# A change to a kernel

A Trainium2 kernel in raw Bass for eight cores. Each change is traced through the code before it is run; then its result is given, and at the end why.

## The inputs

From the reference program:

~~~python
D_MODEL = 1024
BATCH = 1
SEQ = 512
DEPTH = 1
DEC_BATCH = 1
DEC_SEQ = 32
PAST_LEN = 512
CHUNK = 64
EPS = 1e-6
GLA_HEADS = 4
GLA_DK = 128
GLA_DV = 256
GLA_RANK = 16
GLA_TAU = 16.0
SWA_HEADS = 16
SWA_KV_HEADS = 2
SWA_HD = 64
SWA_GROUP = SWA_HEADS // SWA_KV_HEADS
WINDOW = 128
WIN_CHUNKS = WINDOW // CHUNK
D_FF = 2816
GLA_QK_W = GLA_HEADS * GLA_DK
GLA_V_W = GLA_HEADS * GLA_DV
SWA_Q_W = SWA_HEADS * SWA_HD
SWA_KV_W = SWA_KV_HEADS * SWA_HD
SPLITS = (GLA_QK_W, GLA_QK_W, GLA_V_W, GLA_V_W, GLA_RANK,
          SWA_Q_W, SWA_KV_W, SWA_KV_W, D_MODEL, D_MODEL)
IN_W = sum(SPLITS)
kernel_name = "hybrid_gla_swa_macaron_stream_step"
_drawn_inputs = setup_inputs
def setup_inputs(seed: int = 0) -> dict:
    key = jax.random.key(seed)
    ks = jax.random.split(key, 24)
    f32 = jnp.float32
    def nrm(k, shape, scale):
        return jax.random.normal(k, shape, f32) * scale
    L = DEPTH
    return {
        "x_prompt": nrm(ks[0], (BATCH, SEQ, D_MODEL), 1.0),
        "x_sample": nrm(ks[1], (DEC_BATCH, DEC_SEQ, D_MODEL), 1.0),
        "state_gla": nrm(ks[2], (L, DEC_BATCH, GLA_HEADS, GLA_DK, GLA_DV), 1.0),
        "cache_swa_k": nrm(ks[3], (L, DEC_BATCH, WINDOW, SWA_KV_HEADS, SWA_HD), 1.0),
        "cache_swa_v": nrm(ks[4], (L, DEC_BATCH, WINDOW, SWA_KV_HEADS, SWA_HD), 1.0),
        "norm_ffn1": 1.0 + nrm(ks[5], (L, D_MODEL), 0.02),
        "w_ffn1_in": nrm(ks[6], (L, D_MODEL, 2 * D_FF), D_MODEL ** -0.5),
        "w_ffn1_out": nrm(ks[7], (L, D_FF, D_MODEL), D_FF ** -0.5),
        "norm_mix": 1.0 + nrm(ks[8], (L, D_MODEL), 0.02),
        "w_in": nrm(ks[9], (L, D_MODEL, IN_W), D_MODEL ** -0.5),
        "w_gla_gate_up": nrm(ks[10], (L, GLA_RANK, GLA_QK_W), GLA_RANK ** -0.5),
        "b_gla_gate": nrm(ks[11], (L, GLA_QK_W), 0.1),
        "gla_norm": 1.0 + nrm(ks[12], (L, GLA_DV), 0.02),
        "swa_sinks": nrm(ks[13], (L, SWA_HEADS), 0.5),
        "w_branch_gla": nrm(ks[14], (L, GLA_V_W, D_MODEL), GLA_V_W ** -0.5),
        "w_branch_swa": nrm(ks[15], (L, SWA_Q_W, D_MODEL), SWA_Q_W ** -0.5),
        "w_out": nrm(ks[16], (L, D_MODEL, D_MODEL), D_MODEL ** -0.5),
        "norm_ffn2": 1.0 + nrm(ks[17], (L, D_MODEL), 0.02),
        "w_ffn2_in": nrm(ks[18], (L, D_MODEL, 2 * D_FF), D_MODEL ** -0.5),
        "w_ffn2_out": nrm(ks[19], (L, D_FF, D_MODEL), D_FF ** -0.5),
        "norm_final": 1.0 + nrm(ks[20], (D_MODEL,), 0.02),
    }
def setup_inputs(seed=0):
    import zlib
    import numpy as np
    out = dict(_drawn_inputs(seed))
    spreads = {}
    factors = {'norm_ffn1': 4.602,
     'gla_norm': 53.244,
     'swa_sinks': 200.0,
     'norm_ffn2': 20.745,
     'norm_final': 25.809,
     'w_branch_swa': 20.127}
    for name, (base, spread) in spreads.items():
        noise = np.random.default_rng([zlib.crc32(name.encode()), seed]).standard_normal(out[name].shape)
        drawn = base * np.exp(spread * noise) if base else spread * noise
        out[name] = __import__('jax').numpy.asarray(drawn.astype(out[name].dtype))
    for name, factor in factors.items():
        out[name] = (out[name] * factor).astype(out[name].dtype)
    return out
~~~

## The kernel

This version passes the check below. Parts that the changes do not touch are left out, as marked.

~~~python
from contextlib import ExitStack
import concourse.bass as bass
from concourse import mybir
import numpy as np
ALU = mybir.AluOpType
ACT = mybir.ActivationFunctionType
F32 = mybir.dt.float32
F32R = mybir.dt.float32r
AX_X = mybir.AxisListType.X
NCORES = 8
P = 128
D = 1024
KD = D // P
NP, NS = 512, 32
T = NP
OWN = NP // NCORES
PRE = T - OWN
NO = OWN + NS
DFF = 2816
KF = DFF // P
EPS = 1e-6
GH, GDK, GDV, GRANK = 4, 128, 256, 16
GTAU = 16.0
SH, SKV, SHD, WIN = 16, 2, 64, 128
SG = SH // SKV
KEYS_O, KEYS_S = WIN + OWN, WIN + NS
# ... lines 27 to 30 left out
NT = T // P
# ... lines 32 to 37 left out
K_WIN = K_LM + NLV * (NO // 2)
# ... lines 39 to 45 left out
STEPS_O, STEPS_S = SG // 2, 2
NSTEP = STEPS_O + STEPS_S
NG = G_SINK + 2 * NSTEP
FO_SPLIT = ((0, 8), (8, 7), (15, 7))
UC = KD * P
BC = 512
KT_UNIT = UC // BC
NB = D // BC
HB = BC // 2
# ... lines 55 to 91 left out
def program_order():
    steps, unit, block = [], 0, 0
    def add(kind, name, n_units=0):
# ... lines 95 to 114 left out
    for kind, name in MIX_ORDER:
# ... lines 116 to 137 left out
STEPS, N_UNITS = program_order()
# ... lines 139 to 159 left out
    bank, before, last, count = [], [], {}, [0, 0]
# ... lines 161 to 168 left out
BANK, BEFORE = bank_order()
# ... lines 170 to 191 left out
RAW_SLOT = slots({0: RAW, **dict(zip(U_GROW, RAW_GROWN))})
PART_SLOT = slots({0: WPARTS, U_LATE: WPARTS_LATE}, NATIVE)
# ... lines 194 to 207 left out
def build(nc, a, outs):
    (x_in, w_f1i, w_f1o, w_mix, w_f2, table, vectors, state_in, cache_kT, cache_vT, cache_v, rows_gla,
         rows_fin) = a
    o_y, o_state, o_kp, o_vp, o_ks, o_vs = outs
    with ExitStack() as ctx:
        def sem(name):
            return ctx.enter_context(nc.semaphore(name))
# ... lines 215 to 217 left out
            def place(self, name, shape, dt=F32):
                size = (int(np.prod(shape[1:])) * 4 + 31) // 32 * 32
                assert self.at + size <= self.end, (name, self.at + size - self.end)
                t = nc.alloc_sbuf_tensor_at(name, shape, dt, offset=self.at)
                self.at += size
                return t
# ... lines 224 to 240 left out
        xt = whole.place("xt", [NO, D])
        state = whole.place("state", [P, GH, GDV])
        gup = whole.place("gup", [3 * 2 * GRANK, GH * GDK], F32R)
        small = whole.place("small", [P, 88])
# ... lines 245 to 247 left out
        X, XSIZE = whole.at, KD * T * 4
# ... lines 249 to 264 left out
        gv = r.place("gv", [P, 2, NT, GDV])
# ... lines 266 to 269 left out
        kdT = r.place("kdT", [P, GH, NT, P])
# ... lines 271 to 273 left out
        LATE2 = r.at
        kst_o = r.place("kst_o", [P, SKV, KEYS_O])
        kst_s = r.place("kst_s", [P, SKV, KEYS_S])
        vkeys = r.place("vkeys", [P, 3, P])
# ... lines 278 to 285 stand in the diff
        bo = r.place("bo", [P, GH, NO])
        osum = r.place("osum", [P, KD, NO])
        OSHL = r.at
        osHL = r.place("osHL", [P, KD, 2, NO], F32R)
        gA = r.place("gA", [NO, D])
        gB = r.place("gB", [NO, D])
# ... lines 292 to 294 left out
        ob = instead(OB, "ob", [NO, GH, GDV])
# ... lines 296 to 318 left out
        fin_row = r.place("fin_row", [NO, D])
        r = Region(SQS, 2 * T * 4)
        gla_row = r.place("gla_row", [NO, GDV])
        junk = r.place("junk", [NO, BC])
        qtok = junk
        hidt = Region(FP, 2 * T * 4).place("hidt", [NO, 2, HB])
        hid2 = Region(HID2, HID + HIDSIZE - HID2).place("hid2", [P, KF, 2, NO], F32R)
        ident, ones = tab[:, K_ID:K_ID + P], tab[:, K_ONE:K_ONE + P]
        eps, one = tab[:, K_EPS:K_EPS + 1], tab[:, K_1:K_1 + 1]
        win_mask = tab[:, K_WIN:K_WIN + KEYS_O]
# ... lines 329 to 337 stand in the diff
        s_const = sem("s_const")
        s_vec = sem("s_vec")
        s_x = [sem(f"s_x{i}") for i in range(KD // 2)]
        s_raw = [sem(f"s_raw{i}") for i in range(RAW + sum(RAW_GROWN))]
# ... lines 342 to 344 left out
        s_unit = sem("s_unit")
# ... lines 346 to 350 left out
        s_fin_row = sem("s_fin_row")
        s_h = sem("s_h")
        s_high = sem("s_high")
        s_state = sem("s_state")
        s_warm = sem("s_warm")
        s_sq = sem("s_sq")
        s_nrm = sem("s_nrm")
# ... lines 358 to 363 stand in the diff
        s_tanh = sem("s_tanh")
        s_hid = sem("s_hid")
        s_hO = sem("s_hO")
        s_mixin = sem("s_mixin")
# ... lines 368 to 376 left out
        s_gx = sem("s_gx")
        s_A = sem("s_A")
        s_srs = sem("s_srs")
# ... lines 380 to 391 stand in the diff
        def arrived(u):
            s, _, turn = RAW_SLOT[u]
            return s_raw[s], 16 * turn
        def parts(u):
            return wH[PART_SLOT[u][0]], wL[PART_SLOT[u][0]]
        def emptied(kind, name, blocks=1):
            return s_free, BLOCK_OF[kind, name] + blocks
        attention = [(kind, name) for kind, name, units, _ in STEPS if not units and kind not in NO_BLOCK]
        def filled(kind, name):
            if (kind, name) in UNITS_OF:
                return s_unit, UNITS_OF[kind, name][-1] + 1
            return s_att, attention.index((kind, name)) + 1
# ... lines 404 to 411 left out
        def gate_raw(u):
            r = raw[RAW_SLOT[u][0]][:, 0:KD * GRANK].rearrange("p (k r) -> p k r", k=KD)
            return r.unsqueeze(2).broadcast_to([P, KD, 3, GRANK])
        def gate_up_raw(u):
            return raw[RAW_SLOT[u][0]][0:3 * 2 * GRANK, KD * GRANK:KD * GRANK + GH * GDK]
        def halves(x, f, late):
            return x.rearrange("p h (a t f) -> p h a t f", t=2, f=f)[:, :, :, late, :]
        def level_tokens(f):
# ... lines 420 to 428 stand in the diff
            def load(u):
                s, prev, _ = RAW_SLOT[u]
                n = unit_cols(u)
# ... lines 432 to 441 left out
                if prev in NATIVE:
                    sp.wait_ge(s_unit, prev + 1)
                elif prev is not None:
                    sp.wait_ge(*parted(prev))
                elif s >= RAW:
                    grown = [i for i in range(len(RAW_GROWN)) if s >= RAW + sum(RAW_GROWN[:i])][-1]
                    sp.wait_ge(*emptied(*FREED_BY[grown], 2 if FREED_BY[grown][0] in TWO_BLOCKS else 1))
                sp.dma_start(raw[s][:, 0:n], src).then_inc(s_raw[s], 16)
            sp.dma_start(vec[:, :], vectors).then_inc(s_vec, 16)
            load(0)
            load(1)
            for i in range(2, KD // 2):
# ... lines 454 to 462 stand in the diff
            for u in range(N_UNITS):
                if u == U_MIX:
                    gate = gate_columns(parts(u)[0], u)
                    pool.wait_ge(s_wH, SPLIT_RANK[u])
                    pool.tensor_tensor(gate[:, :, :, 1], gate_raw(u), gate[:, :, :, 0].bitcast(F32), ALU.subtract
                                       ).then_inc(s_gate_low, 1)
                    pool.wait_ge(s_gate_low, 1)
                    pool.tensor_tensor(gup[:, :], gate_up_raw(u), gup[:, :].bitcast(F32), ALU.subtract
                                       ).then_inc(s_low_pool, 1)
                elif low_on_pool(u) and u not in NATIVE:
                    n = unit_cols(u)
                    high, low = parts(u)
                    pool.wait_ge(s_wH, SPLIT_RANK[u])
                    pool.tensor_tensor(low[:, 0:n], raw[RAW_SLOT[u][0]][:, 0:n], high[:, 0:n].bitcast(F32),
                                       ALU.subtract).then_inc(s_low_pool, 1)
        @block.tensor
        def _(pe):
            def mm(out, lhsT, rhs, start=True, stop=True):
                return pe.matmul(out, lhsT, rhs, start=start, stop=stop, skip_group_check=True)
# ... lines 482 to 485 left out
            def three(out, u, c, xH, xL, start, stop):
                high, low = (w[:, c * P:(c + 1) * P] for w in parts(u))
# ... lines 488 to 490 left out
            def full_block(b, units, xH, xL, split=((0, KD),), ready=None):
                out = bank_free(b)
                last = split[-1][0] + split[-1][1]
                for u, (k0, n) in zip(units, split):
                    pe.wait_ge(*parted(u))
                    for k in range(k0, k0 + n):
                        if ready is not None:
                            pe.wait_ge(ready[0], ready[1] + k + 1)
                        m = three(out[:, :], u, k - k0, xH[:, k], xL[:, k], k == 0, k == last - 1)
                    m.then_inc(s_unit, 1)
            def window_block(b, u):
                out = bank_free(b)
                pe.wait_ge(*parted(u))
                for k in range(KD):
                    m = three(out[:, S0:T], u, k, hH[:, k, S0:T], hL[:, k, S0:T], k == 0, k == KD - 1)
                m.then_inc(s_unit, 1)
            def own_part(b, u, part, last, xHL, k0, ready):
                out = bank_free(b) if part == 0 else banks[BANK[b]]
                high, low = parts(u)
                pe.wait_ge(*parted(u))
                if ready is not None:
                    pe.wait_ge(*ready)
                for i in range(KT_UNIT):
                    k, cols = k0 + i, slice(i * BC, (i + 1) * BC)
                    mm(out[0:NO, :], xHL[:, k, 0], high[:, cols], start=(part == 0 and i == 0), stop=False)
# ... lines 516 to 521 stand in the diff
                if ready is not None:
                    pe.wait_ge(*ready)
                for i in range(KT_UNIT):
                    m = mm(out[0:NO, :], x[:, k0 + i], raw[RAW_SLOT[u][0]][:, i * BC:(i + 1) * BC], start=False,
                           stop=(last and i == KT_UNIT - 1))
                m.then_inc(s_unit, 1)
            def features(b, x, tiles):
                out = bank_free(b)
                for i, c in enumerate(tiles):
                    m = pe.transpose(out[:, i * NO:(i + 1) * NO], x[:, c * P:(c + 1) * P], ident[0:NO, 0:NO])
                m.then_inc(s_att, 1)
            def norm(n):
                pe.wait_ge(s_acc, (KD - 1) * (n + 1))
                if n:
                    pe.wait_ge(s_rstd, n)
                mm(norm_bank[:, :], ones, sqsum[:, :]).then_inc(s_nrm, 1)
            def first_blocks():
# ... lines 539 to 541 left out
                def low_of_x(k):
                    pe.wait_ge(s_h, k + 1)
                    for u in range(2):
                        m = mm(banks[u][:, :], parts(u)[0][:, k * P:(k + 1) * P], hL[:, k], start=False,
                               stop=(k == KD - 1))
                        if k == KD - 1:
                            m.then_inc(s_unit, 1)
                def low_of_w(u, k):
                    if k == 0:
                        pe.wait_ge(*parted(u))
# ... lines 552 to 569 left out
            for kind, name, units, b in STEPS:
# ... lines 571 to 582 left out
                elif kind == "GLR":
                    out = bank_free(b)
                    u, rows = units[0], 3 * 2 * GRANK
                    pe.wait_ge(*parted(u))
# ... lines 587 to 591 left out
                    m.then_inc(s_unit, 1)
# ... lines 593 to 597 left out
                elif kind in PARTED:
                    part, last = name[1], name[1] == PARTS[kind] - 1
                    half = min(part * NB // (KD // KT_UNIT), NB - 1)
                    k0 = part * KT_UNIT
                    x, x32, ready = {
                        "BS": (osHL, osum, (s_os, 1)),
                        "BG": (ogHL, og32, emptied("OG", half)),
                        "WO": (mHL, m32, emptied("MT", half)),
                        "F2I": (hO, osum, (s_xt, half + 1)),
                        "F2O": (hid2, None, emptied("HT", part)),
                    }.get(kind, (hO, hO32, (s_hO, 1)))
                    if kind in ("BG", "WO"):
                        k0 = part // 2 * KT_UNIT
                    if units[0] in NATIVE:
# ... lines 612 to 617 stand in the diff
                    pe.wait_ge(s_xf, 1)
                    out = bank_free(b)
                    for i in range(BC // P):
                        m = pe.transpose(out[0:NO, i * P:(i + 1) * P], xf[:, name * (BC // P) + i], ident)
                    m.then_inc(s_att, 1)
                elif kind == "QT":
                    pe.wait_ge(*emptied("SQ", name))
                    features(b, qtok, range(BC // P))
                elif kind == "GT":
                    pe.wait_ge(*emptied("GQ", 0))
# ... lines 628 to 634 left out
                elif kind == "XT":
                    pe.wait_ge(*emptied("WO", name))
                    features(b, xt, range(4 * name, 4 * name + 4))
                elif kind == "HT":
                    pe.wait_ge(*emptied("F2I", name))
                    features(b, hidt[:, name % 2], range(HB // P))
                elif kind == "VK":
                    pe.wait_ge(*emptied("SV", 0))
# ... lines 643 to 646 left out
                elif kind == "LG":
                    pe.wait_ge(*emptied("GLR", 0))
                    mm(bank_free(b)[:, :], gup[:, name * P:(name + 1) * P], glr[:, :]).then_inc(s_att, 1)
# ... lines 650 to 656 left out
                elif kind == "VT":
                    pe.wait_ge(*emptied("GV", name))
                    out = bank_free(b)
                    for t in range(NT):
                        n = min(P, PRE - t * P)
                        pe.transpose(out[0:n, t * P:(t + 1) * P], vtmp[:, name % 2, t * P:t * P + n], ident)
                    out = bank_free(b + 1)
                    pe.transpose(out[0:NO, 0:P], vtmp[:, name % 2, T:T + NO], ident).then_inc(s_att, 1)
                elif kind == "PS":
                    pe.wait_ge(*emptied("PT", name))
# ... lines 667 to 673 stand in the diff
                    keys, _ = attention_shape(name)
                    if name < STEPS_O:
                        q, k = qo[:, 2 * name:2 * name + 2, :], kst_o
                        pe.wait_ge(*emptied("QT", name // 2))
                    else:
                        q, k = qs[:, 4 * (name - STEPS_O):4 * (name - STEPS_O) + 4, :], kst_s
                        pe.wait_ge(*emptied("QT", name - STEPS_O))
                    pe.wait_ge(s_kst, 1)
                    mm(bank_free(b)[:, 0:SKV * keys], q.rearrange("p j t -> p (j t)"),
                       k[:, :, :].rearrange("p g k -> p (g k)")).then_inc(s_att, 1)
                elif kind == "PR":
                    keys, rest = attention_shape(name)
                    pe.wait_ge(s_pr, name + 1)
                    out = bank_free(b)
                    for g in range(SKV):
                        for i, n in enumerate((WIN, rest)):
                            m = pe.transpose(out[0:n, (2 * g + i) * P:(2 * g + i + 1) * P],
# ... lines 691 to 704 stand in the diff
                    pe.transpose(bank_free(b)[:, 0:P], otok[:, :], ident).then_inc(s_att, 1)
                elif kind == "DG":
                    pe.wait_ge(s_gx, 1)
                    out = bank_free(b)
                    for h in range(GH):
                        m = mm(out[0:NO, h * NO:(h + 1) * NO], kg[:, h], qg[:, h])
# ... lines 711 to 723 left out
                elif kind == "OX":
                    pe.wait_ge(s_A, name + 1)
                    pe.wait_ge(*emptied("KT", 0))
                    pe.wait_ge(*emptied("VT", 2 * name + 1, 2))
                    pe.wait_ge(*emptied("PS", name))
# ... lines 729 to 733 left out
                    mm(out[:, 0:GDV], kdTo[0:NO, name], v).then_inc(s_att, 1)
        @block.scalar
        def _(act):
            links = 0
            def link(ins):
                nonlocal links
                links += 1
                ins.then_inc(s_act, 1)
                act.wait_ge(s_act, links)
            def split(u):
                if u in NATIVE:
                    return
                s, prev, _ = PART_SLOT[u]
                n = unit_cols(u)
                act.wait_ge(*arrived(u))
                if prev is not None:
                    act.wait_ge(s_unit, prev + 1)
                elif s >= WPARTS:
                    act.wait_ge(s_unit, U_LAST_FULL + 1)
                if u == U_MIX:
                    act.activation(gate_columns(wH[s], u)[:, :, :, 0], gate_raw(u), ACT.Copy)
                    rows = slice(2 * 2 * GRANK, 3 * 2 * GRANK)
                    act.wait_ge(s_gate_zero, 1)
                    act.activation(gup[rows, :], gate_up_raw(u)[rows], ACT.Copy).then_inc(s_wH, 1)
                    return
                act.activation(wH[s][:, 0:n], raw[RAW_SLOT[u][0]][:, 0:n], ACT.Copy).then_inc(s_wH, 1)
            def square(n, k):
# ... lines 761 to 770 stand in the diff
                act.activation(rstd[:, :], rstd[:, :], ACT.Exp, scale=-0.5).then_inc(s_rstd, 1)
            for i in range(2):
                act.dma_start(xT[:, 2 * i:2 * i + 2, :], x_in[:, 2 * i:2 * i + 2, :]).then_inc(s_x[i], 16)
            act.preload_act_table_set("natural_log_exp_and_others")
            split(0)
            act.wait_ge(s_vec, 16)
            for k in range(KD):
                act.wait_ge(s_x[k // 2], 16)
                act.activation(hH[:, k], xT[:, k], ACT.Copy, scale=vec[:, G_FFN1 + k:G_FFN1 + k + 1]
# ... lines 780 to 788 left out
            for kind, name, units, b in STEPS:
                for u in units:
                    for v in SPLITS_AT[u]:
                        split(v)
                if kind == "F1I" and name[1] == 0:
                    act.wait_ge(*emptied(kind, name))
                    act.activation(ft[:, :], fg[:, :], ACT.Tanh, scale=0.5).then_inc(s_tanh, 1)
                elif kind == "F1O":
                    if name == 0:
                        act.preload_act_table_set("natural_log_exp_and_others")
# ... lines 799 to 804 stand in the diff
                                   ).then_inc(s_xsq, 1)
                    act.wait_ge(s_xsq, (0 if kind == "WO" else NB) + name[0] + 1)
                elif kind == "F2I" and name[1] == PARTS[kind] - 1:
                    if name[0]:
                        act.wait_ge(*emptied("F2I", name[0] - 1))
                    act.wait_ge(s_half, 1)
                    act.wait_ge(*filled("F2I", name[0]))
                    act.activation(ft[0:NO, 0:HB], banks[BANK[b]][0:NO, 0:HB], ACT.Tanh, scale=rs_half
                                   ).then_inc(s_tanh, 1)
                    if name[0] == NF2 - 1:
                        act.preload_act_table_set("natural_log_exp_and_others")
                elif kind == "NM":
                    if name == 0:
# ... lines 818 to 825 stand in the diff
                    all_rstd(1)
                    act.wait_ge(s_unit, U_MIX)
                    act.dma_start(cvc[:, :], cache_v).then_inc(s_mixin, 16)
                    act.dma_start(state[:, :, :], state_in).then_inc(s_state, 16)
                    for g in range(SKV):
# ... lines 831 to 838 stand in the diff
                        act.dma_start(out_p, new[:, KEYS_O - WIN:KEYS_O]).then_inc(s_out, 16)
                        act.dma_start(out_s[:, WIN - NS:WIN], new[:, KEYS_O:NWIN]).then_inc(s_out, 16)
                        act.dma_start(out_s[:, 0:WIN - NS], src[:, NS:WIN]).then_inc(s_out, 16)
                elif kind == "SP":
                    act.wait_ge(*emptied("LG", name))
                    la = la2[name % 2]
                    link(act.activation(la1[:, :], la[:, :], ACT.Abs))
                    link(act.activation(la1[:, :], la1[:, :], ACT.Exp, scale=-1.0))
                    act.activation(la1[:, :], la1[:, :], ACT.Ln, bias=one).then_inc(s_sp, 1)
                elif kind == "DE":
                    act.wait_ge(s_gb, name + 1)
                    act.activation(kdec[:, name % 2, 0:PRE], gb[:, name % 2, 0:PRE], ACT.Exp, scale=-1.0 / GTAU,
                                   bias=nb[:, name:name + 1]).then_inc(s_kde, 1)
                elif kind == "GE":
                    act.wait_ge(s_gd, 1)
                    act.activation(lev[:, :, :, :], lev[:, :, :, :], ACT.Exp, scale=1.0 / GTAU)
                    act.activation(qeb[:, :, :], bo[:, :, :], ACT.Exp, scale=1.0 / GTAU)
                    act.activation(kdo[:, :, :], kdo[:, :, :], ACT.Exp, scale=1.0 / GTAU).then_inc(s_ge, 1)
                elif kind == "EX":
                    keys, _ = attention_shape(name)
                    act.wait_ge(s_nm, name + 1)
                    if name >= 2:
# ... lines 861 to 872 stand in the diff
                elif kind == "GN":
                    link(act.activation(sln[0:NO], ssq[0:NO], ACT.Ln, scale=1.0 / GDV, bias=eps[0:NO]))
                    act.activation(srs[0:NO], sln[0:NO], ACT.Exp, scale=-0.5).then_inc(s_srs, 1)
                    act.wait_ge(*emptied("OX", GH - 1, 2))
                    act.dma_start(o_state, state[:, :, :]).then_inc(s_out, 16)
                    act.dma_start(fin_row[:, :], rows_fin).then_inc(s_fin_row, 16)
                elif kind == "TH":
                    gate, src, dst = (("GR", go, tgo), ("GB", gB, gB), ("GA", gA, gA))[name]
                    act.wait_ge(*emptied(gate, NB - 1))
                    act.activation(dst[:, :], src[:, :], ACT.Tanh, scale=0.5).then_inc(s_gate, 1)
# ... lines 883 to 885 left out
        def _(dve):
            links = 0
            def link(ins):
                nonlocal links
                links += 1
                ins.then_inc(s_dve, 1)
                dve.wait_ge(s_dve, links)
            def empty(ins, b):
                ins.then_inc(s_free, 1)
                dve.wait_ge(s_free, b + 1)
            def copy(dst, src):
                return dve.tensor_scalar(dst, src, 1.0, None, ALU.mult)
            def low(u):
# ... lines 899 to 901 left out
                high, part = parts(u)
# ... lines 903 to 905 left out
            def split_in(k, gain):
                g = vec[:, gain + k:gain + k + 1]
                link(dve.tensor_scalar(hH[:, k], xT[:, k], g, None, ALU.mult))
                dve.scalar_tensor_tensor(out=hL[:, k], in0=xT[:, k], scalar=g, in1=hH[:, k].bitcast(F32),
                                         op0=ALU.mult, op1=ALU.subtract).then_inc(s_h, 1)
            def add_squares(n, k):
                dve.wait_ge(s_sq, KD * n + k + 1)
                dve.tensor_tensor(sqsum[:, :], sqsum[:, :], sqs[:, k % 2, :], ALU.add).then_inc(s_acc, 1)
# ... lines 914 to 924 left out
            def all_parts(xHL, signal):
                link(copy(xHL[:, :, 0], osum[:, :, :]))
                dve.tensor_tensor(xHL[:, :, 1], osum[:, :, :], xHL[:, :, 0].bitcast(F32), ALU.subtract
                                  ).then_inc(signal, 1)
# ... lines 929 to 938 left out
            low(0)
            for k in range(KD):
                if k == 1:
                    low(1)
                dve.wait_ge(s_high, k + 1)
                dve.scalar_tensor_tensor(out=hL[:, k], in0=xT[:, k], scalar=vec[:, G_FFN1 + k:G_FFN1 + k + 1],
                                         in1=hH[:, k].bitcast(F32), op0=ALU.mult, op1=ALU.subtract
# ... lines 946 to 951 stand in the diff
                    for v in LOWS_AT[u]:
                        low(v)
                if kind in PARTED:
                    if name[1] < PARTS[kind] - 1:
                        continue
                    name = name[0]
                    cols = slice(name * BC, (name + 1) * BC)
                if kind == "F2I" and name == 0:
                    dve.wait_ge(s_rstd, 3)
                    dve.tensor_tensor(rs_2, rs, rs, ALU.mult)
                    dve.tensor_scalar(rs_half, rs, 0.5, None, ALU.mult).then_inc(s_half, 1)
                    dve.wait_ge(s_half, 1)
                if kind == "NM":
                    if name == 0:
                        dve.wait_ge(s_rstd, 1)
                    elif name == 1:
                        add_squares(1, KD - 1)
                        dve.tensor_copy(xf[:, :, 0:OWN], xT[:, :, PRE:T])
                        dve.tensor_copy(xf[:, :, OWN:NO], xT[:, :, S0:W0]).then_inc(s_xf, 1)
# ... lines 971 to 977 stand in the diff
                        link(dve.tensor_tensor(osum[:, :, :], osum[:, :, :], vec[:, G_MIX:G_MIX + KD].unsqueeze(2)
                                               .broadcast_to([P, KD, NO]), ALU.mult))
                        for q in range(NB):
                            k = slice(2 * q * KT_UNIT, (2 * q + 1) * KT_UNIT)
                            k32 = slice((2 * q + 1) * KT_UNIT, (2 * q + 2) * KT_UNIT)
                            link(copy(hO[:, k, 0], osum[:, k]))
                            dve.tensor_tensor(hO[:, k, 1], osum[:, k], hO[:, k, 0].bitcast(F32), ALU.subtract)
# ... lines 985 to 1000 stand in the diff
                    dve.wait_ge(*filled(kind, name))
                if kind == "F1I":
                    j, up = name
                    if not up:
                        empty(dve.tensor_tensor(fg[:, :], out[:, :], rstd[:, :], ALU.mult), b)
                    else:
                        empty(dve.tensor_tensor(fp[:, :], out[:, :], rstd[:, :], ALU.mult), b)
                        dve.wait_ge(s_tanh, j + 1)
                        link(dve.scalar_tensor_tensor(out=fs[:, :], in0=ft[:, :], scalar=1.0, in1=fg[:, :],
                                                      op0=ALU.add, op1=ALU.mult))
# ... lines 1011 to 1067 left out
                elif kind == "GK":
                    dve.tensor_tensor(gk[:, name % 2], out[:, :], rstd[:, :], ALU.mult)
                    dve.tensor_tensor(kg[:, name, 0:OWN], out[:, PRE:T], rstd[:, PRE:T], ALU.mult)
                    empty(dve.tensor_tensor(kg[:, name, OWN:NO], out[:, S0:W0], rstd[:, S0:W0], ALU.mult), b)
                elif kind == "GV":
                    v = vtmp[:, name % 2]
                    dve.tensor_tensor(v[:, 0:T], out[:, :], rstd[:, :], ALU.mult)
                    dve.tensor_tensor(v[:, T:T + OWN], out[:, PRE:T], rstd[:, PRE:T], ALU.mult)
                    empty(dve.tensor_tensor(v[:, T + OWN:T + NO], out[:, S0:W0], rstd[:, S0:W0], ALU.mult), b)
                elif kind in ("SQ", "GQ"):
# ... lines 1078 to 1086 stand in the diff
                elif kind in ("GR", "GA", "GB"):
                    empty(copy({"GR": go, "GA": gA, "GB": gB}[kind][:, cols], out[0:NO, :]), b)
                elif kind == "BS":
                    dve.wait_ge(s_gate, 2)
                    empty(dve.scalar_tensor_tensor(out=mB[:, cols], in0=gB[:, cols], scalar=1.0, in1=out[0:NO, :],
                                                   op0=ALU.add, op1=ALU.mult), b)
                elif kind == "BG":
                    dve.wait_ge(s_gate, 3)
                    empty(dve.scalar_tensor_tensor(out=fs[0:NO, :], in0=gA[:, cols], scalar=1.0, in1=out[0:NO, :],
                                                   op0=ALU.add, op1=ALU.mult), b)
                    dve.tensor_tensor(mB[:, cols], fs[0:NO, :], mB[:, cols], ALU.add).then_inc(s_m, 1)
                    dve.wait_ge(s_m, name + 1)
# ... lines 1099 to 1109 stand in the diff
                    link(dve.scalar_tensor_tensor(out=la[:, :], in0=la[:, :], scalar=0.0, in1=la1[:, :],
                                                  op0=ALU.min, op1=ALU.subtract))
                    link(dve.tensor_tensor_scan(gb[:, name % 2], tab[:, K_RST:K_RST + T], la[:, :], 0.0, ALU.mult,
                                                ALU.add))
                    dve.tensor_scalar(nb[:, name:name + 1], gb[:, name % 2, PRE - 1:PRE], 1.0 / GTAU, None, ALU.mult)
                    gather(bo[:, name], gb[:, name % 2]).then_inc(s_gb, 1)
                elif kind == "KD":
                    dve.wait_ge(s_kde, name + 1)
                    dve.tensor_tensor(kdec[:, name % 2, 0:PRE], kdec[:, name % 2, 0:PRE], gk[:, name % 2, 0:PRE],
# ... lines 1119 to 1127 left out
                elif kind == "VT":
                    c = slice(name % 2 * P, (name % 2 + 1) * P)
                    n = PRE - (NT - 1) * P
                    dve.tensor_copy(gv[:, name // 2 % 2, 0:NT - 1, c],
                                    out[:, 0:(NT - 1) * P].rearrange("p (t d) -> p t d", d=P))
                    empty(dve.tensor_copy(gv[0:n, name // 2 % 2, NT - 1, c], out[0:n, (NT - 1) * P:NT * P]), b)
                    empty(dve.tensor_copy(gvo[0:NO, name * P:(name + 1) * P], banks[BANK[b + 1]][0:NO, 0:P]), b + 1)
                elif kind == "PS":
                    dve.wait_ge(s_state, 16)
                    empty(dve.scalar_tensor_tensor(out=state[:, name], in0=state[:, name],
                                                   scalar=tab[:, K_FIRST:K_FIRST + 1], in1=out[:, 0:GDV],
                                                   op0=ALU.mult, op1=ALU.add), b)
# ... lines 1140 to 1157 stand in the diff
                    dve.tensor_copy(pts[:, name % 2, :, 0, :], turned[:, :, 0, :])
# ... lines 1159 to 1165 stand in the diff
                elif kind == "OT":
                    if name < STEPS_O:
                        dst, t = osum[:, 2 * name:2 * name + 2, 0:OWN], OWN
                    else:
                        s = name - STEPS_O
                        dst, t = osum[:, 4 * s:4 * s + 4, OWN:NO], NS
                    empty(copy(dst, out[:, 0:P].rearrange("p (j t) -> p j t", t=t)), b)
                    if name == NSTEP - 1:
# ... lines 1174 to 1243 left out
def core_table(core):
# ... lines 1245 to 1254 left out
    kept = (np.arange(P) >= OWN) == (core == 0)
# ... lines 1256 to 1265 left out
def mixing_units(w_in, w_bgla, w_bswa, w_out, gate_up):
# ... lines 1267 to 1274 left out
    units = []
    for name in MIX_UNITS:
        kind = name[:2]
        if kind == "GL":
            units.append(gate)
        elif kind in first:
# ... lines 1281 to 1290 left out
def ffn2_units(w_in, w_out):
    units = []
# ... lines 1293 to 1298 left out
def vector_columns(norm_ffn1, norm_mix, norm_ffn2, b_gate, sinks):
    cols = [v.reshape(-1, P).T for v in (norm_ffn1, norm_mix, norm_ffn2, b_gate)]
# ... lines 1301 to 1304 left out
    return np.concatenate(cols, axis=1)
_OUTS = [(NO, D), (P, GH, GDV), (P, WIN), (P, WIN), (P, WIN), (P, WIN)]
def kernel(x_prompt, x_sample, state_gla, cache_swa_k, cache_swa_v, norm_ffn1, w_ffn1_in, w_ffn1_out, norm_mix, w_in,
# ... lines 1308 to 1330 left out
    for core in range(NCORES):
# ... lines 1332 to 1340 left out
    outs = [nc.dram_tensor(f"out_{i}", shape, F32, kind="ExternalOutput").ap() for i, shape in enumerate(_OUTS)]
# ... lines 1342 to 1353 left out
~~~

## The check

Each version is built for the chip and then run in the instruction-level simulator with its race detector on. The run must end, and the outputs must be finite and agree with the reference within bounds. A version can fail by a data race, a semaphore race, a deadlock, NaN or inf, wrong values, a read of memory that it has not written, or a refusal by the build. The simulator fills memory that was never written with NaN and refuses most reads of bytes that still belong to an earlier tile.

## Change 1, to the kernel above

~~~diff
--- before.py
+++ after.py
@@ -278,8 +278,8 @@
         cvc = r.place("cvc", [P, P])
         qo = r.place("qo", [P, SG, OWN])
         qs = r.place("qs", [P, SG, NS])
-        smax = r.place("smax", [P, 2, SKV * (KEYS_O + 1)])
-        probs = r.place("probs", [P, 2, SKV, KEYS_O + 1])
+        smax = r.place("smax", [P, 2, SKV * KEYS_O])
+        probs = r.place("probs", [P, 2, SKV, KEYS_O])
         pts = r.place("pts", [P, 2, SKV, 2, P])
         qg = r.place("qg", [P, GH, NO])
         kg = r.place("kg", [P, GH, NO])
@@ -329,9 +329,9 @@
         eL, ssq, sln, srs = (small[:, 4 * i:4 * i + 4] for i in range(4))
         nb = small[:, 20:24]
         xsq, rs, rs_half, rs_2 = (small[0:NO, c:c + n] for c, n in ((80, 2), (82, 1), (83, 1), (84, 1)))
-        xsum = small[0:NO, 85:86]
-        rden = small[:, 28:30]
-        top, den = (small[:, 30 + 2 * NSTEP * i:30 + 2 * NSTEP * (i + 1)] for i in range(2))
+        xsum, xsq_last, mean_first = (small[0:NO, c:c + 1] for c in (85, 86, 87))
+        mx, rden = small[:, 26:28], small[:, 28:30]
+        nmax, esum, den, negsink = (small[:, 30 + 2 * NSTEP * i:30 + 2 * NSTEP * (i + 1)] for i in range(4))
         sink = vec[:, G_SINK:G_SINK + 2 * NSTEP]
         banks = [ctx.enter_context(nc.psum_tensor(f"bank{i}", [P, 512], F32)) for i in range(RING + OWN_BANKS)]
         norm_bank = ctx.enter_context(nc.psum_tensor("norm_bank", [P, 512], F32))
@@ -358,6 +358,9 @@
         s_acc = sem("s_acc")
         s_xsq = sem("s_xsq")
         s_xsum = sem("s_xsum")
+        s_cols = sem("s_cols")
+        s_first_cols = sem("s_first_cols")
+        s_scaled = sem("s_scaled")
         s_half = sem("s_half")
         s_xf = sem("s_xf")
         s_rstd = sem("s_rstd")
@@ -380,12 +383,12 @@
         s_obn = sem("s_obn")
         s_gate = sem("s_gate")
         s_nm = sem("s_nm")
-        s_sink = sem("s_sink")
         s_pr = sem("s_pr")
         s_m = sem("s_m")
         s_xt = sem("s_xt")
         s_os = sem("s_os")
         s_y = sem("s_y")
+        s_y_last = sem("s_y_last")
         s_out = sem("s_out")
         def parted(u):
             return (s_low_pool if low_on_pool(u) else s_low_dve), LOW_RANK[u]
@@ -420,9 +423,6 @@
             return OWN if f == OWN // 2 else NO
         def attention_shape(s):
             return (KEYS_O, OWN) if s < STEPS_O else (KEYS_S, NS)
-        def logits(s):
-            keys, _ = attention_shape(s)
-            return smax[:, s % 2, 0:SKV * (keys + 1)].rearrange("p (g k) -> p g k", g=SKV)
         block = ctx.enter_context(nc.Block())
         @block.sync
         def _(sp):
@@ -454,9 +454,8 @@
                 sp.dma_start(xT[:, 2 * i:2 * i + 2, :], x_in[:, 2 * i:2 * i + 2, :]).then_inc(s_x[i], 16)
             for u in range(2, N_UNITS):
                 load(u)
-            for q in range(NB):
-                sp.wait_ge(s_y, q + 1)
-                sp.dma_start(o_y[:, q * BC:(q + 1) * BC], xt[:, q * BC:(q + 1) * BC]).then_inc(s_out, 16)
+            sp.wait_ge(s_y_last, 1)
+            sp.dma_start(o_y[:, BC:D], fin_row[:, BC:D]).then_inc(s_out, 16)
             sp.wait_ge(s_out, 16 * (7 + NB))
         @block.gpsimd
         def _(pool):
@@ -516,6 +515,18 @@
                     mm(out[0:NO, :], xHL[:, k, 1], high[:, cols], start=False, stop=False)
                     m = mm(out[0:NO, :], xHL[:, k, 0], low[:, cols], start=False, stop=(last and i == KT_UNIT - 1))
                 m.then_inc(s_unit, 1)
+            def last_part(b, u, xHL, k0, ready):
+                high, low = parts(u)
+                pe.wait_ge(*parted(u))
+                pe.wait_ge(*ready)
+                for half, (out, signal) in enumerate(((banks[BANK[b]], s_cols), (norm_bank, s_unit))):
+                    to = slice(0, HB)
+                    for i in range(KT_UNIT):
+                        cols = slice(i * BC + half * HB, i * BC + (half + 1) * HB)
+                        mm(out[0:NO, to], xHL[:, k0 + i, 0], high[:, cols], start=(half == 1 and i == 0), stop=False)
+                        mm(out[0:NO, to], xHL[:, k0 + i, 1], high[:, cols], start=False, stop=False)
+                        m = mm(out[0:NO, to], xHL[:, k0 + i, 0], low[:, cols], start=False, stop=(i == KT_UNIT - 1))
+                    m.then_inc(signal, 1)
             def native_part(b, u, last, x, k0, ready):
                 out = banks[BANK[b]]
                 pe.wait_ge(*arrived(u))
@@ -612,6 +623,8 @@
                         if kind not in ("BS", "F2I"):
                             k0 = part // 2 * KT_UNIT
                         native_part(b, units[0], last, x32, k0, ready)
+                    elif units[0] == N_UNITS - 1:
+                        last_part(b, units[0], x, k0, ready)
                     else:
                         own_part(b, units[0], part, last, x, k0, ready)
                 elif kind == "XI":
@@ -667,7 +680,8 @@
                     pe.wait_ge(*emptied("VT", 2 * name + 1, 2))
                     out = bank_free(b)
                     for t in range(NT):
-                        m = mm(out[:, 0:GDV], kdT[:, name, t, :], gv[:, name % 2, t, :], start=(t == 0),
+                        n = min(P, PRE - t * P)
+                        m = mm(out[:, 0:GDV], kdT[0:n, name, t, :], gv[0:n, name % 2, t, :], start=(t == 0),
                                stop=(t == NT - 1))
                     m.then_inc(s_att, 1)
                 elif kind == "SC":
@@ -691,14 +705,15 @@
                                              probs[:, name % 2, g, i * WIN:i * WIN + n], ident)
                     m.then_inc(s_att, 1)
                 elif kind == "AV":
+                    keys, rest = attention_shape(name)
                     pe.wait_ge(*emptied("PR", name))
                     pe.wait_ge(*emptied("VK", 0))
                     v = (vkeys[:, 0], vkeys[:, 1]) if name < STEPS_O else (cvc, vkeys[:, 2])
                     out = bank_free(b)
                     for g in range(SKV):
-                        for i in range(2):
-                            m = mm(out[:, g * SHD:(g + 1) * SHD], pts[:, name % 2, g, i, :],
-                                   v[i][:, g * SHD:(g + 1) * SHD], start=(i == 0), stop=(i == 1))
+                        for i, n in enumerate((WIN, rest)):
+                            m = mm(out[:, g * SHD:(g + 1) * SHD], pts[0:n, name % 2, g, i, :],
+                                   v[i][0:n, g * SHD:(g + 1) * SHD], start=(i == 0), stop=(i == 1))
                     m.then_inc(s_att, 1)
                 elif kind == "OT":
                     pe.wait_ge(*emptied("AV", name))
@@ -761,10 +776,6 @@
                 if k >= 3:
                     act.wait_ge(s_acc, (KD - 1) * n + k - 2)
                 act.activation(sqs[:, k % 2, :] if k else sqsum[:, :], xT[:, k], ACT.Square).then_inc(s_sq, 1)
-            def sink_logits(s):
-                keys, _ = attention_shape(s)
-                return act.activation(logits(s)[:, :, keys:keys + 1], sink[:, 2 * s:2 * s + 2].unsqueeze(2), ACT.Copy,
-                                      scale=-1.0)
             def all_rstd(n):
                 act.wait_ge(s_nrm, n + 1)
                 link(act.activation(rstd[:, :], norm_bank[:, :], ACT.Ln, scale=1.0 / D, bias=eps))
@@ -799,6 +810,13 @@
                     act.wait_ge(*emptied(kind, name))
                     square(1, name)
                 elif kind in ("WO", "F2O") and name[1] == PARTS[kind] - 1:
+                    if name[0] and kind == "F2O":
+                        act.wait_ge(s_first_cols, 1)
+                        act.activation(junk[:, 0:HB], xt[:, BC:BC + HB], ACT.Square, accum_out=xsq[:, 1:2]
+                                       ).then_inc(s_xsq, 1)
+                        act.wait_ge(*emptied(kind, name[0]))
+                        link(act.activation(junk[:, HB:BC], xt[:, BC + HB:D], ACT.Square, accum_out=xsq_last))
+                        continue
                     act.wait_ge(*emptied(kind, name[0]))
                     cols = slice(name[0] * BC, (name[0] + 1) * BC)
                     act.activation(junk[:, :], xt[:, cols], ACT.Square, accum_out=xsq[:, name[0]:name[0] + 1]
@@ -818,8 +836,17 @@
                         all_rstd(name)
                     elif name > 1:
                         act.wait_ge(s_xsum, name - 1)
-                        link(act.activation(rs, xsum, ACT.Ln, scale=1.0 / D, bias=eps[0:NO]))
+                        if name == 2:
+                            link(act.activation(rs, xsum, ACT.Ln, scale=1.0 / D, bias=eps[0:NO]))
+                        else:
+                            link(act.activation(rs, xsq_last, ACT.Ln, scale=1.0 / D, bias=mean_first))
                         act.activation(rs, rs, ACT.Exp, scale=-0.5).then_inc(s_rstd, 1)
+                        if name == 3:
+                            act.wait_ge(s_scaled, 1)
+                            act.wait_ge(s_rstd, 4)
+                            act.activation(fin_row[:, 0:BC], fin_row[:, 0:BC], ACT.Copy, scale=rs).then_inc(s_y, 1)
+                            act.wait_ge(s_y, 1)
+                            act.dma_start(o_y[:, 0:BC], fin_row[:, 0:BC]).then_inc(s_out, 16)
                         if name == 2:
                             act.preload_act_table_set("exp_and_others")
                 elif kind == "RS":
@@ -831,8 +858,6 @@
                         rows = slice(g * SHD, (g + 1) * SHD)
                         act.dma_start(kst_s[rows, g, 0:WIN], cache_kT[rows, :]).then_inc(s_mixin, 16)
                     act.dma_start(gla_row[:, :], rows_gla).then_inc(s_gla_row, 16)
-                    for step in range(2):
-                        sink_logits(step).then_inc(s_sink, 1)
                 elif kind == "VK":
                     act.wait_ge(*emptied("SV", 0))
                     for new, src, out_p, out_s in ((kT, cache_kT, o_kp, o_ks), (vw, cache_vT, o_vp, o_vs)):
@@ -861,12 +886,10 @@
                         act.wait_ge(*filled("PR", name - 2))
                     for g in range(SKV):
                         c = 2 * name + g
-                        m = act.activation(probs[:, name % 2, g, 0:keys + 1], logits(name)[:, g], ACT.Exp, scale=-1.0,
-                                           bias=top[:, c:c + 1], accum_out=den[:, c:c + 1])
-                    if name + 2 < NSTEP:
-                        link(m)
-                        m = sink_logits(name + 2)
-                    m.then_inc(s_pr, 1)
+                        act.activation(probs[:, name % 2, g, 0:keys], smax[:, name % 2, g * keys:(g + 1) * keys],
+                                       ACT.Exp, scale=SHD ** -0.5, bias=nmax[:, c:c + 1], accum_out=den[:, c:c + 1])
+                    c = slice(2 * name, 2 * name + 2)
+                    act.activation(esum[:, c], esum[:, c], ACT.Exp).then_inc(s_pr, 1)
                 elif kind == "OQ":
                     act.wait_ge(*emptied("OX", name))
                     link(act.activation(junk[:, 0:GDV], ob[:, name], ACT.Square, accum_out=ssq[0:NO, name:name + 1]))
@@ -946,6 +969,7 @@
                                          ).then_inc(s_h, 1)
             for k in range(1, KD):
                 add_squares(0, k)
+            link(dve.tensor_scalar(negsink, sink, -1.0, None, ALU.mult))
             dve.wait_ge(s_const, 16)
             for kind, name, units, b in STEPS:
                 for u in units:
@@ -971,7 +995,6 @@
                         for k in (kst_o, kst_s):
                             dve.memset(k[0:SHD, 1, :], 0.0)
                             dve.memset(k[SHD:P, 0, :], 0.0)
-                        dve.memset(vkeys[:, 1:3, :], 0.0)
                         dve.wait_ge(s_rstd, 2)
                         normed(slice(0, OWN), slice(PRE, T))
                         link(normed(slice(OWN, NO), slice(S0, W0)))
@@ -985,16 +1008,28 @@
                             m = dve.tensor_copy(hO32[:, q * KT_UNIT:(q + 1) * KT_UNIT], osum[:, k32])
                         m.then_inc(s_hO, 1)
                         link(dve.memset(lev[:, 0, :, OWN:NO], MASKED))
+                    elif name == 2:
+                        dve.wait_ge(s_xsq, NB)
+                        dve.tensor_tensor(xsum, xsq[:, 0:1], xsq[:, 1:2], ALU.add).then_inc(s_xsum, 1)
                     else:
-                        dve.wait_ge(s_xsq, NB * (name - 1))
-                        dve.tensor_tensor(xsum, xsq[:, 0:1], xsq[:, 1:2], ALU.add).then_inc(s_xsum, 1)
-                    if name == 3:
                         dve.wait_ge(s_rstd, 4)
-                        dve.wait_ge(s_fin_row, 16)
-                        for q in range(NB):
-                            c = slice(q * BC, (q + 1) * BC)
-                            dve.scalar_tensor_tensor(out=xt[:, c], in0=xt[:, c], scalar=rs, in1=fin_row[:, c],
-                                                     op0=ALU.mult, op1=ALU.mult).then_inc(s_y, 1)
+                        dve.tensor_scalar(fin_row[:, BC:D], fin_row[:, BC:D], rs, None, ALU.mult).then_inc(s_y_last, 1)
+                    continue
+                if kind == "F2O" and name == NB - 1:
+                    out = banks[BANK[b]]
+                    dve.wait_ge(s_fin_row, 16)
+                    dve.tensor_tensor(fin_row[:, 0:BC], xt[:, 0:BC], fin_row[:, 0:BC], ALU.mult).then_inc(s_scaled, 1)
+                    dve.wait_ge(s_cols, 1)
+                    dve.scalar_tensor_tensor(out=xt[:, BC:D], in0=out[0:NO, :], scalar=0.25, in1=xt[:, BC:D],
+                                             op0=ALU.mult, op1=ALU.add).then_inc(s_first_cols, 1)
+                    dve.wait_ge(s_first_cols, 1)
+                    dve.wait_ge(*filled(kind, name))
+                    empty(dve.scalar_tensor_tensor(out=xt[:, BC + HB:D], in0=norm_bank[0:NO, 0:HB], scalar=0.25,
+                                                   in1=xt[:, BC + HB:D], op0=ALU.mult, op1=ALU.add), b)
+                    dve.wait_ge(s_xsq, 2 * NB)
+                    link(dve.tensor_tensor(xsum, xsq[:, 0:1], xsq[:, 1:2], ALU.add))
+                    dve.tensor_scalar(mean_first, xsum, 1.0 / D, EPS, ALU.mult, ALU.add).then_inc(s_xsum, 1)
+                    link(dve.tensor_tensor(fin_row[:, BC:D], xt[:, BC:D], fin_row[:, BC:D], ALU.mult))
                     continue
                 if kind not in NO_BLOCK:
                     out = banks[BANK[b]]
@@ -1078,9 +1113,8 @@
                     empty(copy(qtok[:, :], out[0:NO, :]), b)
                 elif kind == "QT":
                     q = out[:, 0:4 * NO].rearrange("p (j t) -> p j t", j=4)
-                    dve.tensor_scalar(qo[:, 4 * name:4 * name + 4], q[:, :, 0:OWN], -SHD ** -0.5, None, ALU.mult)
-                    empty(dve.tensor_scalar(qs[:, 4 * name:4 * name + 4], q[:, :, OWN:NO], -SHD ** -0.5, None, ALU.mult),
-                          b)
+                    copy(qo[:, 4 * name:4 * name + 4], q[:, :, 0:OWN])
+                    empty(copy(qs[:, 4 * name:4 * name + 4], q[:, :, OWN:NO]), b)
                 elif kind == "GT":
                     empty(dve.tensor_scalar(qg[:, :, :], out[:, 0:4 * NO].rearrange("p (h t) -> p h t", h=GH),
                                             GDK ** -0.5, None, ALU.mult), b)
@@ -1099,11 +1133,6 @@
                 elif kind == "LG":
                     empty(dve.tensor_scalar(la2[name % 2][:, :], out[:, :], vec[:, G_BG + name:G_BG + name + 1], None,
                                             ALU.add), b)
-                    if name == 0:
-                        n = PRE - (NT - 1) * P
-                        dve.memset(pts[:, :, :, 1, :], 0.0)
-                        dve.memset(kdT[n:P, :, NT - 1, :], 0.0)
-                        dve.memset(gv[n:P, :, NT - 1, :], 0.0)
                 elif kind == "LA":
                     la = la2[name % 2]
                     dve.wait_ge(s_sp, name + 1)
@@ -1140,18 +1169,19 @@
                 elif kind == "SC":
                     keys, _ = attention_shape(name)
                     scores = out[:, 0:SKV * keys].rearrange("p (g k) -> p g k", g=SKV)
-                    kept = logits(name)
+                    kept = smax[:, name % 2, 0:SKV * keys].rearrange("p (g k) -> p g k", g=SKV)
                     c = slice(2 * name, 2 * name + 2)
                     if name >= 2:
                         dve.wait_ge(s_pr, name - 1)
+                    if name < STEPS_O:
+                        empty(dve.tensor_tensor(kept, scores, win_mask.unsqueeze(1).broadcast_to([P, SKV, keys]),
+                                                ALU.add), b)
                     else:
-                        dve.wait_ge(s_sink, name + 1)
-                    if name < STEPS_O:
-                        empty(dve.tensor_tensor(kept[:, :, 0:keys], scores,
-                                                win_mask.unsqueeze(1).broadcast_to([P, SKV, keys]), ALU.subtract), b)
-                    else:
-                        empty(dve.tensor_copy(kept[:, :, 0:keys], scores), b)
-                    dve.tensor_reduce(top[:, c], kept, AX_X, ALU.min).then_inc(s_nm, 1)
+                        empty(dve.tensor_copy(kept, scores), b)
+                    link(dve.tensor_reduce(mx, kept, AX_X, ALU.max))
+                    link(dve.scalar_tensor_tensor(out=nmax[:, c], in0=mx, scalar=-SHD ** -0.5, in1=negsink[:, c],
+                                                  op0=ALU.mult, op1=ALU.min))
+                    dve.tensor_tensor(esum[:, c], sink[:, c], nmax[:, c], ALU.add).then_inc(s_nm, 1)
                 elif kind == "PR":
                     _, n = attention_shape(name)
                     turned = out[:, :].rearrange("p (g i q) -> p g i q", g=SKV, i=2)
@@ -1159,7 +1189,8 @@
                     empty(dve.tensor_copy(pts[0:n, name % 2, :, 1, :], turned[0:n, :, 1, :]), b)
                 elif kind == "AV":
                     c = slice(2 * name, 2 * name + 2)
-                    link(dve.reciprocal(rden, den[:, c]))
+                    link(dve.tensor_tensor(rden, den[:, c], esum[:, c], ALU.add))
+                    link(dve.reciprocal(rden, rden))
                     empty(dve.tensor_tensor(otok[:, :].rearrange("p (g d) -> p g d", g=SKV),
                                             out[:, 0:P].rearrange("p (g d) -> p g d", g=SKV),
                                             rden.unsqueeze(2).broadcast_to([P, SKV, SHD]), ALU.mult), b)
~~~

### Trace

1. The diff in order.
 - `smax` and `probs` lose the sink column.
 - `small` is re-cut: `xsq_last`, `mean_first`, `mx`, `nmax`, `esum`, `negsink` are new and `den` moves.
 - `s_cols`, `s_first_cols`, `s_scaled`, `s_y_last` arrive and `s_sink` goes.
 - `logits` goes. SP stores only the upper half of `o_y`, from `fin_row`.
 - `last_part` is new and splits the last unit over its own bank and `norm_bank`.
 - PS and AV contract over `0:n` partitions, and the memsets of `vkeys`, `pts`, `kdT`, `gv` go.
 - ACT: RS, F2O, NM 3 and EX change. DVE: NM 2/3, last F2O, QT, SC and AV change.

2. Columns of `small` (88). STEPS_O = 4 and STEPS_S = 2, so NSTEP = 6 and 2*NSTEP = 12. `nmax` is 30:42, `esum` 42:54, `den` 54:66, `negsink` 66:78. `xsq` is 80:82, then `rs` 82, `rs_half` 83, `rs_2` 84, `xsum` 85, `xsq_last` 86, `mean_first` 87. `mx` is 26:28 between `nb` (20:24) and `rden` (28:30). No overlap, and 87 is the last legal column.

3. Is `vec` loaded when `negsink` is computed? The DVE has already read `vec` in the `hL` loop, after `dve.wait_ge(s_high, k + 1)`. The ACT writes `hH` only after `act.wait_ge(s_vec, 16)`. The new line follows that loop and is linked, so the read is ordered.

4. Softmax algebra. QT now stores plain q; SC adds the mask and takes the maximum. `nmax` = min(-mx/8, -sink) = -max(mx/8, sink). EX gives exp(s/8 + nmax) ≤ 1, and `esum` = exp(sink + nmax) ≤ 1. Can the denominator be zero with sinks scaled by 200? Whichever of the two attains the maximum contributes about 1, so `den + esum` ≥ about 1. The mask is now also divided by 8; its value lies in left-out lines, but it was subtracted from negated logits, so its sign (negative) suits the new add. An ordinary large mask survives the division.

5. Ordering of the softmax buffers. SC links `mx`, then `nmax`, then increments `s_nm` on `esum`; EX waits `name + 1`. EX increments `s_pr` once, on the last ACT instruction, and the Trainium skill's PSUM page calls the ScalarE queue strict FIFO, so both `probs` writes precede it. SC 2 waits `s_pr` ≥ 1 (EX 0 done) before rewriting slot 0; SC 5 waits 4 (EX 3 done, slot 1). `probs` reuse keeps `filled("PR", name - 2)`. `den` and `esum` reach the DVE at AV through `s_pr`, PE's PR, the DVE's PR, PE's AV and `s_att`. `rden` is linked twice, and the previous multiply that read it was waited for by `empty`.

6. Strides: SC lays groups at g*keys in `smax`, and EX reads `g * keys:(g + 1) * keys`. 2*192 = 384 and 2*160 = 320 both fit. `probs` width 192 = WIN + OWN covers the PR slices 0:128 and 128:192 (or 128:160).

7. Removed memsets. AV reads `pts[0:n]`: PR writes all partitions for i = 0, and `pts[0:n, ..., 1, :]` with the same rest (64 or 32). `vkeys[0:64, 1]` and `vkeys[0:32, 2]` are the key rows WIN onward; the VK write is left out, but those are exactly the counts the shapes require. PS: n = 128, 128, 128, 64, since PRE = 448. VT writes `gv[0:n, ..., NT - 1, c]` with n = 64. The PT copy into `kdT` is left out; the deleted memset covered only `n:P`, consistent with 0:n being written. Operands start at partition 0 with equal K on both sides.

8. `last_part`. With KT_UNIT = 2, F2O has 11 parts per block. Half 0 accumulates columns 0:256 into the block's bank with no start, then raises `s_cols`. Half 1 puts the last part's product for columns 256:512 into `norm_bank[0:NO, 0:256]`, starting at i = 0. Is the second half of the sum lost? The DVE's first add takes all 512 bank columns, whose columns 256:512 hold the earlier parts; the second adds the `norm_bank` remainder. The sum is complete. Assuming the last unit is not in NATIVE, whose definition is left out, this branch is reached.

9. Bank hazards. The DVE reads the block's bank after `s_cols` while PE writes `norm_bank`, a different [P, 512] F32 tensor filling a bank. The PSUM page allows a synchronised read of a partial sum inside a group. `norm_bank` was last read by ACT in `all_rstd(1)`, far before through `s_rstd` 2 and `s_hO`. The DVE reads it after `filled(kind, name)`, raised by the last matmul.

10. Factor 0.25: the tanh form of sigmoid gives one half and the macaron residual another, with `rs_2` = rs*rs carrying the norm. The old line is left out; 0.25 is consistent.

11. Counts at the end. `s_xsq`: WO 2, F2O block 0 makes 3, the new Square makes 4, matching `2 * NB`. Cycle? ACT waits `s_first_cols`, increments `s_xsq`, then waits `emptied`; the DVE raises `s_first_cols`, empties, then waits `s_xsq` 4. No cycle. ACT's Square reads columns 512:768 while the DVE writes 768:1024: disjoint. `junk[:, 0:HB]` follows the earlier block's `s_xsq` wait.

12. NM 3: the DVE sets `mean_first` = (sum of 768 squares)/D + EPS and makes `s_xsum` 2; ACT waits `name - 1` = 2. `xsq_last` was linked. Ln(xsq_last/D + mean_first) is the full mean. `xsum` was last read by ACT before `s_rstd` 3, which the DVE awaited at F2I.

13. Output. The DVE multiplies `fin_row[:, 0:BC]` after `s_fin_row` and raises `s_scaled`; ACT waits it and `s_rstd` 4, scales, waits `s_y`, then stores. The upper half is linked, scaled by the DVE, and stored after `s_y_last`. `s_out`: six from VK, one state, two y = 9, equal to 7 + NB.

14. Weighing: the riskiest new access is the DVE's read of a bank whose upper half is unfinished while PE fills `norm_bank`. The separate bank and `dve.wait_ge(s_cols, 1)` followed by `filled` close it. What remains open is only in left-out lines (mask size, VK and PT writes). The forecast is a pass.

Verdict before the run: it passes the check (chance of passing: 85 in 100).

### Result

The version passed the check. It also gave the right result on a Trainium2 chip.

## Why change 1 passed

A near version failed with a data race:

~~~text
PsumBankConflict: PSUM bank conflict (core 0): DVE READ(bank6) and the earlier PE WRITE(bank6) both use PSUM bank 6, partitions 0-31, and nothing orders them: the earlier instruction is PE instruction #2792 and engine DVE is only synchronized with PE instructions through #2786.
Prior Instruction I-4379 :  PE Matmult out=[dt.float32@bank6_set+256:[[512, 96], [1, 256]]] in=[dt.float32r@wL5_138_set+768:[[1024, 128], [1, 256]], dt.float32r@hid2_143_set+4032:[[4224, 128], [1, 96]]] start_tensor_calc=False stop_tensor_calc=True tile_size=(128, 128) tile_position=(0, 0)  update:S[s_unit]++1
[cut]
~~~

From that version to this one:

~~~diff
--- before.py
+++ after.py
@@ -517,12 +517,12 @@
                 m.then_inc(s_unit, 1)
             def last_part(b, u, xHL, k0, ready):
-                out, (high, low) = banks[BANK[b]], parts(u)
+                high, low = parts(u)
                 pe.wait_ge(*parted(u))
                 pe.wait_ge(*ready)
-                for half, signal in enumerate((s_cols, s_unit)):
-                    to = slice(half * HB, (half + 1) * HB)
+                for half, (out, signal) in enumerate(((banks[BANK[b]], s_cols), (norm_bank, s_unit))):
+                    to = slice(0, HB)
                     for i in range(KT_UNIT):
                         cols = slice(i * BC + half * HB, i * BC + (half + 1) * HB)
-                        mm(out[0:NO, to], xHL[:, k0 + i, 0], high[:, cols], start=False, stop=False)
+                        mm(out[0:NO, to], xHL[:, k0 + i, 0], high[:, cols], start=(half == 1 and i == 0), stop=False)
                         mm(out[0:NO, to], xHL[:, k0 + i, 1], high[:, cols], start=False, stop=False)
                         m = mm(out[0:NO, to], xHL[:, k0 + i, 0], low[:, cols], start=False, stop=(i == KT_UNIT - 1))
@@ -1021,13 +1021,13 @@
                     dve.tensor_tensor(fin_row[:, 0:BC], xt[:, 0:BC], fin_row[:, 0:BC], ALU.mult).then_inc(s_scaled, 1)
                     dve.wait_ge(s_cols, 1)
-                    dve.scalar_tensor_tensor(out=xt[:, BC:BC + HB], in0=out[0:NO, 0:HB], scalar=0.25,
-                                             in1=xt[:, BC:BC + HB], op0=ALU.mult, op1=ALU.add).then_inc(s_first_cols, 1)
+                    dve.scalar_tensor_tensor(out=xt[:, BC:D], in0=out[0:NO, :], scalar=0.25, in1=xt[:, BC:D],
+                                             op0=ALU.mult, op1=ALU.add).then_inc(s_first_cols, 1)
+                    dve.wait_ge(s_first_cols, 1)
                     dve.wait_ge(*filled(kind, name))
-                    empty(dve.scalar_tensor_tensor(out=xt[:, BC + HB:D], in0=out[0:NO, HB:BC], scalar=0.25,
+                    empty(dve.scalar_tensor_tensor(out=xt[:, BC + HB:D], in0=norm_bank[0:NO, 0:HB], scalar=0.25,
                                                    in1=xt[:, BC + HB:D], op0=ALU.mult, op1=ALU.add), b)
                     dve.wait_ge(s_xsq, 2 * NB)
                     link(dve.tensor_tensor(xsum, xsq[:, 0:1], xsq[:, 1:2], ALU.add))
                     dve.tensor_scalar(mean_first, xsum, 1.0 / D, EPS, ALU.mult, ALU.add).then_inc(s_xsum, 1)
-                    dve.wait_ge(s_first_cols, 1)
                     link(dve.tensor_tensor(fin_row[:, BC:D], xt[:, BC:D], fin_row[:, BC:D], ALU.mult))
                     continue
~~~

The easiest place to break is the early read of the last block. DVE adds that bank into `xt[:, BC:D]` after `s_cols`, while PE goes straight on with the second half. The pair `((banks[BANK[b]], s_cols), (norm_bank, s_unit))` keeps this right: half 1 opens a fresh group in `norm_bank` with `start=(half == 1 and i == 0)`. The 512-column add takes half 0 and the earlier parts; after `filled(kind, name)` a second add takes the remainder, and the preceding `dve.wait_ge(s_first_cols, 1)` orders the two writes of `xt[:, BC + HB:D]`.

The near version kept both halves in `banks[BANK[b]]`, in disjoint columns. Its message names a PE write at `bank6_set+256`, 256 wide, that updates `s_unit`: the last matmul of half 1. Each half has 2 × 3 = 6 matmuls, so #2786 is the last of half 0 and #2792 the last of half 1. DVE was synchronized only through #2786, so the reader is the `scalar_tensor_tensor` behind `s_cols`; the other read of the bank comes after `filled(kind, name)`, which waits for `s_unit`. The rule, from the message and the Trainium skill's PSUM page, goes by bank and quadrant, not column. On a chip the near version's overlap could raise PSUM_COLLISION (not run).

The trace in hindsight. The forecast was right. Step 9 decided it: DVE reads one bank while PE writes another, and the second read follows `s_unit`. Step 8 supplied the sum that makes the split complete. One label is false: step 12 puts the DVE's `mean_first` under NM 3, but the DVE computes it in the last F2O step and NM 3 only uses it, on ACT; the counts and the order that the step gives hold. Recounted: 22 / 2 = 11 parts; `s_xsq` 2 + 1 + 1 = 4; `s_out` 6 + 1 + 2 = 9 = 7 + NB.

Step 4 (mask size), step 7 (VK and PT writes), step 8 (`NATIVE`) and step 10 (the old 0.25 line) rested on left-out lines; the pass settles them for these inputs. Step 11 cleared the `xt` columns for ACT's Square; it did not mention that the two DVE adds overlap in columns 768:1024, which `dve.wait_ge(s_first_cols, 1)` closes.

To carry over. When a change reads part of a PSUM result early, check that the matmuls still running write a different bank, since disjoint columns of one bank and quadrant still conflict. Then check that the two partial sums are each added once and in a waited order.
